# Projected softplus-weighted attention, pooling, gated convolution and windowed softmax attention

A Trainium2 kernel in raw Bass, and a series of changes to it. Each change is traced through the code, then its result is given.

The kernel streams 104 weight blocks through two slots: ACT copies each block's high part, Pool subtracts to get the low part, and PE accumulates the projection into PSUM banks 0 and 1, which DVE scales out. Four passes of `pair` run 24 attention units each, with scores in banks 2 to 5, outputs in bank 6 and turned values in bank 7; the softplus, exponential and running-sum steps alternate between ACT and DVE. Later stages do memory attention, pooling, a gated convolution over eight chunks, and windowed softmax attention over the heads in groups. All ordering is by hand: every hand-over has a counting semaphore, and each engine waits for a count worked out from the loop index, held in a register inside `Fori` loops.

## The inputs

The reference program's inputs, by name, type and shape:

~~~text
x: float32 [1, 1024, 1024]
mem: float32 [1, 256, 1024]
norm_g: float32 [1, 1024]
w_in: float32 [1, 1024, 3072]
pool_w: float32 [1, 4, 64, 64]
pool_scale: float32 [1, 256]
mem_norm_g: float32 [1, 1024]
w_mem_kv: float32 [1, 1024, 512]
q_norm_g: float32 [1, 64]
k_norm_g: float32 [1, 64]
w_out: float32 [1, 1024, 1024]
ln_a_2: float32 [1, 1024]
w_in_a_2: float32 [1, 1024, 4096]
conv_a_2: float32 [1, 3, 1, 1024]
w_out_a_2: float32 [1, 1024, 1024]
ln_kv_2: float32 [1024]
w_kv_2: float32 [1024, 512]
k_norm_2: float32 [64]
ln_b_2: float32 [1, 1024]
w_in_b_2: float32 [1, 1024, 2048]
q_norm_2: float32 [1, 64]
sinks_2: float32 [1, 16]
w_out_b_2: float32 [1, 1024, 1024]
~~~

## The kernel

This version passes the check below. Parts that the changes do not touch are left out, as marked.

~~~python
import numpy as np
import concourse.bass as bass
from concourse import mybir
from contextlib import ExitStack
F32 = mybir.dt.float32
F32R = mybir.dt.float32r
U32 = mybir.dt.uint32
ACT = mybir.ActivationFunctionType
ALU = mybir.AluOpType
AX = mybir.AxisListType.X
P = 128
D = 1024
KC = D // P
S = 1024
HALF = 512
M = 256
EPS = 1e-6
KB = 1024
BASE = 16512
B_QKV0 = 0
B_PAIR = 3
B_LAST = 15
B_MEM = 19
B_GATE = 23
B_OUT1 = 28
B_CONV = 36
B_OUT2 = 68
B_KV = 76
B_Q2 = 80
B_OUT3 = 96
NBLK = 104
UNITS = 24
PAIRS = 4
GROUPS = 8
C_ID, C_BLK, C_PERM, C_ONES, C_LATE, C_WIN, C_ZERO, C_NU, C_NO, C_END = (
    0, 128, 256, 384, 512, 640, 896, 1024, 1152, 1280)
V_G1, V_GM, V_GA, V_GKV, V_GB, V_CONV, V_PS, V_QG, V_KG, V_QG2, V_KG2, V_SINK, V_CNT, V_INV, V_EPS, V_END = (
    0, 8, 16, 24, 32, 40, 64, 66, 67, 68, 69, 70, 86, 118, 120, 128)
def unit(n):
    hd, u = divmod(n % UNITS, 12)
    half, j = (0, 3 - u) if u < 4 else (1, 11 - u)
    return hd, half, j, max(0, P * j - HALF * half), u in (0, 4), u in (3, 11), P * j >= HALF * half
def before(i, n, lag):
    if isinstance(i, int):
        return UNITS * i + n - lag
    return UNITS * i + max(n - lag, 1)
def reused(ip, hd):
    if isinstance(ip, int):
        return UNITS * (ip - 1) + 12 * hd + 12
    return UNITS * ip + (12 * hd - 12 or 1)
def count(n, what):
    return sum(what(unit(m)) for m in range(n + 1))
def diagonals(n):
    return count(n, lambda u: u[6])
def carries(n):
    return count(n, lambda u: not u[4])
def passes(n):
    return count(n, lambda u: not u[5])
def raw_block(ip):
    return 0 if isinstance(ip, int) and ip == 0 else 4 * ip - 1
def acc_count(half, b, late=False):
    return b + 1 - 4 * (half == 1 and late)
def chunk(t, c, cols=slice(None), rows=slice(None)):
    if isinstance(c, int):
        return t[rows, c, cols]
    return t[rows, bass.ds(c, 1), cols].rearrange("p o n -> p (o n)")
class Chain:
    def __init__(self, eng, sem, i, per):
        self.eng, self.sem, self.i, self.per, self.n = eng, sem, i, per, 0
    def link(self, ins):
        self.n += 1
        ins.then_inc(self.sem, 1)
        self.eng.wait_ge(self.sem, self.i * self.per + self.n)
def build(nc, xT, memT, wall, poolw, consts, vecs, rope, out, x2d, kd):
    ctx = ExitStack()
    with ctx:
        ctx.enter_context(nc.sbuf_tensor("arena", [P, 53120], F32))
        def at(name, kb, shape, dt):
            return nc.alloc_sbuf_tensor_at(name, [P] + shape, dt, offset=BASE + int(kb * KB))
        def sem(name):
            return ctx.enter_context(nc.semaphore(name))
# ... lines 82 to 140 left out
        ps = ctx.enter_context(nc.psum_tensor("ps", [P, 8, HALF], F32))
# ... lines 142 to 149 left out
        def sig(name):
            if name not in sems:
                sems[name] = ctx.enter_context(nc.semaphore(name))
            return sems[name]
# ... lines 154 to 175 left out
        def group_tokens(g):
            if isinstance(g, int):
                return vtok[:, :, g, :]
            return vtok[:, :, bass.ds(g, 1), :].rearrange("p j o d -> p (j o) d")
        def wait(eng, s, v):
            if not isinstance(v, int) or v > 0:
                eng.wait_ge(s, v)
        def apart(eng):
            eng.sem_inc(sig("apart"), 1)
        def block_done(eng, b, late=False, single=False):
            if single:
                wait(eng, acc_ready[0], b + 1)
            else:
                wait(eng, acc_ready[1], acc_count(1, b, late))
        def block_read(eng, b, late=False, single=False):
            wait(eng, acc_free[0], b + 1)
            if not single:
                wait(eng, acc_free[1], acc_count(1, b, late))
# ... lines 194 to 209 left out
        def _(pool):
            with pool.Fori(0, NBLK // 2) as i:
                for s in range(2):
                    pool.wait_ge(w_hi, 2 * i + s + 1)
                    pool.tensor_tensor(wlo[:, s, :, :], wraw[:, s, :, :], whi.bitcast(F32)[:, s, :, :],
                                       ALU.subtract).then_inc(w_lo, 1)
        @block.scalar
        def _(sc):
            def weight_hi(b, slot, rnd, late=False, single=False):
                sc.wait_ge(w_in[slot], 16 * (rnd + 1))
                block_done(sc, b - 2, late, single)
                sc.activation(whi[:, slot, :, :], wraw[:, slot, :, :], ACT.Copy).then_inc(w_hi, 1)
            def stack_hi(ip, hd):
                own, oth = slice(64 * hd, 64 * hd + 64), slice(64 - 64 * hd, 128 - 64 * hd)
                block_read(sc, raw_block(ip) + 1)
                wait(sc, z_ready, reused(ip, hd))
                sc.activation(qh[hd][own, :], qraw[own, :], ACT.Copy, scale=0.125)
                sc.activation(qh[hd][oth, :], qraw[own, :], ACT.Copy, scale=0.125)
                sc.activation(kst[hd][own, :], kraw[own, :], ACT.Copy).then_inc(qk_hi, 1)
            def values_hi(ip, hd):
                sc.wait_ge(vt_ready, 2 * ip + hd + 1)
                wait(sc, pv_done, reused(ip, hd))
                sc.activation(vst[hd][:, :, 0:64], ps[:, 7, :].rearrange("p (j d) -> p j d", d=64),
                              ACT.Copy).then_inc(v_hi, 1)
            def softplus(i, n):
                _, _, _, c0, _, _, _ = unit(n)
                un = UNITS * i + n
                z, e = ps[:, 2 + n % 4, c0:], sp[:, n % 3, c0:]
                sc.wait_ge(z_ready, un + 1)
                wait(sc, l_free, before(i, n, 2))
                sc.activation(e, z, ACT.Abs).then_inc(sp_step, 1)
                sc.wait_ge(sp_step, 2 * un + 1)
                sc.activation(e, e, ACT.Exp, scale=-1.0).then_inc(sp_step, 1)
                sc.wait_ge(sp_step, 2 * un + 2)
                sc.activation(e, e, ACT.Ln, bias=1.0).then_inc(sp_ready, 1)
            def weights_exp(i, n):
                _, _, _, c0, _, _, _ = unit(n)
                un = UNITS * i + n
                sc.wait_ge(ur_done, un + 1)
                wait(sc, a_split, before(i, n, 1))
                sc.activation(af[:, n % 2, c0:], ps[:, 2 + n % 4, c0:], ACT.Exp).then_inc(a_exp, 1)
            def output_low(i, n):
                hd, half = unit(n)[0:2]
                sc.wait_ge(pv_done, UNITS * i + n + 1)
                sc.activation(ytmp[0:64, :], ps[64:128, 6, :], ACT.Copy).then_inc(y_low, 1)
            def norm(index, src, dst, width, scale, log, done, count):
                sc.activation(dst, src, ACT.Ln, bias=vec[:, V_EPS:V_EPS + 1], scale=scale).then_inc(log, 1)
                sc.wait_ge(log, count)
                sc.activation(dst, dst, ACT.Exp, scale=-0.5).then_inc(done, 1)
            def gate(g, src, b, late):
                block_read(sc, b, late)
                sc.activation(src, src, ACT.Silu).then_inc(gate_act, 1)
            def softmax_exp(n, sink, t, sm):
                sc.wait_ge(m_ready, n + 1)
                for q in range(4):
                    ins = sc.activation(t[q], t[q], ACT.Exp, bias=sm[:, 0, q:q + 1], accum_out=sm[:, 1, q:q + 1])
                if sink:
                    ins = sc.activation(sm[:, 2, :], sm[:, 2, :], ACT.Exp)
                ins.then_inc(e_ready, 1)
            def probs_hi(n, dst, src):
                sc.wait_ge(pt_ready, n + 1)
                wait(sc, o_ready, n)
                sc.activation(dst, src, ACT.Copy).then_inc(pt_hi, 1)
            def attended_low(n, dst):
                sc.wait_ge(o_ready, n + 1)
                wait(sc, o_done, n)
                sc.activation(dst, ps[64:128, 6, :], ACT.Copy).then_inc(o_low, 1)
# ... lines 277 to 294 left out
            def pair(i, last):
                for n in range(UNITS):
                    if n % 6 == 0:
                        weight_hi(B_PAIR + 4 * i + n // 6 + 1, (n // 6) % 2, 2 * i + 2 + n // 12)
                    if n + 2 < UNITS or not last:
                        softplus(i, n + 2)
                    if n + 1 < UNITS or not last:
                        weights_exp(i, n + 1)
                    if n == 0:
                        stack_hi(i, 1)
                    if n == 3:
                        values_hi(i, 1)
                    if n == 14 and not last:
                        stack_hi(i + 1, 0)
                    if n == 21 and not last:
                        values_hi(i + 1, 0)
                    if unit(n)[5]:
                        output_low(i, n)
                    if last and n in (13, 19):
                        gate(n // 6 - 2, kraw[:, :], B_LAST + n // 6 - 1, False)
                        sc.preload_act_table_set("natural_log_exp_and_others")
            with sc.Fori(0, PAIRS - 1) as i:
                pair(i, False)
            pair(PAIRS - 1, True)
            gate(2, kraw[:, :], B_LAST + 3, False)
            sc.preload_act_table_set("natural_log_exp_and_others")
            sc.wait_ge(y_done, 4 * PAIRS + 1)
            sc.wait_ge(gate_done, 3)
            sc.dma_start(mx[:, :, :], memT).then_inc(sig("mem_in"), 16)
            sc.wait_ge(sig("pw_zero"), 1)
            for g in range(4):
                own = slice(64 * (g % 2), 64 * (g % 2) + 64)
                sc.dma_start(pw[own, g // 2, own], poolw[g]).then_inc(sig("pw_in"), 16)
            weight_hi(20, 0, 10)
            sc.wait_ge(sig("mem_in"), 16)
            for k in range(KC):
# ... lines 331 to 385 left out
            sc.dma_start(xs[:, :, :], xT).then_inc(sig("x1_in"), 16)
            def out_block(c, b, rnd, s, split, gain, base):
                weight_hi(b + 2, s, rnd, late=True)
                block_read(sc, b, True)
                apart(sc)
                if split:
                    sc.activation(chunk(h1h, c), chunk(xs, c), ACT.Copy,
                                  scale=vec[:, bass.ds(gain + c, 1)]).then_inc(h_hi, 1)
                wait(sc, sq_used, base + c)
                apart(sc)
                sc.activation(sqx[:, :], chunk(xs, c), ACT.Square).then_inc(sq_ready, 1)
            sc.preload_act_table_set("natural_log_exp_and_others")
            sc.wait_ge(h_lo, 2 * KC)
            with sc.Fori(0, KC // 2) as i:
                for s in range(2):
                    out_block(2 * i + s, B_OUT1 + 2 * i + s, B_OUT1 // 2 + i + 1, s, True, V_GA, KC)
            sc.wait_ge(nrm_ready, 2)
            norm(4, ps[:, 2:4, :].rearrange("p a b -> p (a b)"), rbc[:, :], S, 1.0 / D, r_log, r_ready, 7)
            with sc.Fori(0, KC) as c:
                for m in range(4):
                    b = B_CONV + 4 * c + m
                    weight_hi(b + 2, m % 2, B_CONV // 2 + 2 * c + m // 2 + 1, late=True)
                sc.wait_ge(sig("cz_raw"), c + 1)
                sc.activation(ctm[:, :], ctm[:, :], ACT.Silu).then_inc(sig("cz_act"), 1)
                sc.wait_ge(sig("cy_ready"), c + 1)
                apart(sc)
                sc.activation(chunk(h0h, c), cy[:, :], ACT.Copy).then_inc(h_hi, 1)
            sc.preload_act_table_set("natural_log_exp_and_others")
            with sc.Fori(0, KC // 2) as i:
                for s in range(2):
                    out_block(2 * i + s, B_OUT2 + 2 * i + s, B_OUT2 // 2 + i + 1, s, True, V_GKV, 2 * KC)
                    sc.dma_start(chunk(x2d, 2 * i + s), chunk(xs, 2 * i + s))\
                        .then_inc(sig("x2_out"), 16)
            sc.wait_ge(nrm_ready, 3)
            norm(5, ps[:, 2:4, :].rearrange("p a b -> p (a b)"), rbc[:, :], S, 1.0 / D, r_log, r_ready, 8)
# ... lines 421 to 440 left out
                head_norm(k2[:, c, :], c, 0)
            sc.wait_ge(sig("rot_done"), 2)
            sc.dma_start(kd.rearrange("(c p) t -> p c t", p=P), k2[:, :, :]).then_inc(sig("k_out"), 16)
            for q in range(4):
                sc.wait_ge(sig("v2_turned"), q + 1)
                sc.activation(vtok[:, 2 * q:2 * q + 2, :, :].rearrange("p j g d -> p (j g d)"),
                              ps[:, 4 + q % 2, :], ACT.Copy).then_inc(sig("v2_copied"), 1)
            sc.wait_ge(sig("k_out"), 16)
            def group_hi(g):
                sc.wait_ge(sig("kd_used"), g + 1)
                for p in range(2):
                    sc.dma_start(kdup[64 * p:64 * p + 64, :],
                                 kd[bass.ds(64 * g, 64), :]).then_inc(sig("k_in"), 16)
                wait(sc, s_ready, GROUPS * g + GROUPS)
                sc.wait_ge(sig("k_in"), 32 * g + 32)
                sc.activation(kdh[:, :], kdup[:, :], ACT.Copy).then_inc(sig("kg_hi"), 1)
                for q in range(4):
                    own = slice(64 * (q % 2), 64 * (q % 2) + 64)
                    sc.wait_ge(sig("rot_done"), 2 * g + q // 2 + 3)
                    ins = sc.activation(q2s[q][own, :], qro[own, q // 2, :], ACT.Copy)
                ins.then_inc(sig("qg_hi"), 1)
                wait(sc, o_ready, GROUPS * g + GROUPS)
                apart(sc)
                sc.activation(vs2[:, :, 0:64], group_tokens(g), ACT.Copy).then_inc(sig("vg_hi"), 1)
            def q_block(g, b, m):
                block_read(sc, b, True)
                head_norm(qro[:, m, :], 2 + 2 * g + m, 2 * g)
            def z_block(b, k):
                sc.wait_ge(sig("z_raw"), k + 1)
                sc.activation(tq[:, :], tq[:, :], ACT.Silu).then_inc(sig("z_act"), 1)
# ... lines 471 to 481 left out
            def attend(g, last):
                group_hi(g)
                for n in range(-2, GROUPS):
                    G = GROUPS * (g + 1) + n
                    if n + 2 < GROUPS:
                        k0 = P if n + 2 == 0 else 0
                        softmax_exp(G + 2, True, [st[:, q, k0:] for q in range(4)], sm2)
                    if 0 <= n + 1 < GROUPS:
                        k0 = 1 if n + 1 == 0 else 0
                        probs_hi(G + 1, p2h[:, k0:, :], ps[:, 4 + k0:6, :])
                    if n >= 0:
                        attended_low(G, y2t[0:64, :])
                    if not last and n in (2, 4, 6, 7):
                        proj_act(g + 1, (2, 4, 6, 7).index(n))
# ... lines 496 to 510 left out
        def _(ve):
            chain = [0]
            def link(ins):
                chain[0] += 1
                ins.then_inc(sig("dve_chain"), 1)
                ve.wait_ge(sig("dve_chain"), chain[0])
            def read_scaled(dst, b, half, r, late=False, single=False):
                width = M if single else HALF
                ve.wait_ge(acc_ready[half], acc_count(half, b, late))
                ve.tensor_tensor(dst, ps[:, half, 0:width], r, ALU.mult).then_inc(acc_free[half], 1)
            def halves(half):
                return slice(HALF * half, HALF * half + HALF)
            def stack_lo(ip, hd):
                own, oth = slice(64 * hd, 64 * hd + 64), slice(64 - 64 * hd, 128 - 64 * hd)
                ve.wait_ge(qk_hi, 2 * ip + hd + 1)
                ve.scalar_tensor_tensor(ql[hd][own, :], qraw[own, :], 0.125, qh[hd].bitcast(F32)[own, :],
                                        ALU.mult, ALU.subtract)
                ve.tensor_tensor(kst[hd][oth, :], kraw[own, :], kst[hd].bitcast(F32)[own, :],
                                 ALU.subtract).then_inc(qk_stack, 1)
            def values_lo(ip, hd):
                ve.wait_ge(v_hi, 2 * ip + hd + 1)
                ve.tensor_tensor(vst[hd][:, :, 64:128], ps[:, 7, :].rearrange("p (j d) -> p j d", d=64),
                                 vst[hd].bitcast(F32)[:, :, 0:64], ALU.subtract).then_inc(v_stack, 1)
            def softplus_split(i, n):
                _, _, _, c0, _, _, diag = unit(n)
                un = UNITS * i + n
                e = sp[:, n % 3, c0:]
                ve.wait_ge(sp_ready, un + 1)
                ins = ve.scalar_tensor_tensor(e, ps[:, 2 + n % 4, c0:], 0.0, e, ALU.max, ALU.add)
                if diag:
                    ins.then_inc(l_bare, 1)
                    ve.wait_ge(l_bare, 16 * i + diagonals(n))
                    apart(ve)
                    ins = ve.copy_predicated(sp[:, n % 3, c0:c0 + P], late, zero)
                ins.then_inc(l_masked, 1)
                ve.wait_ge(l_masked, un + 1)
                wait(ve, ur_done, un - 1)
                ve.tensor_copy(lhi[:, n % 2, c0:], e).then_inc(l_top, 1)
                ve.wait_ge(l_top, un + 1)
                ve.tensor_tensor(llo[:, n % 2, c0:], e, lhi.bitcast(F32)[:, n % 2, c0:], ALU.subtract)\
                    .then_inc(l_ready, 1)
            def weights_split(i, n):
                _, _, _, c0, _, _, diag = unit(n)
                un = UNITS * i + n
                a = af[:, n % 2, c0:]
                ve.wait_ge(a_exp, un + 1)
                if diag:
                    apart(ve)
                    ve.copy_predicated(af[:, n % 2, c0:c0 + P], late, zero).then_inc(a_masked, 1)
                    ve.wait_ge(a_masked, 16 * i + diagonals(n))
                wait(ve, pv_done, before(i, n, 1))
                ve.tensor_copy(ahi[:, n % 2, c0:], a).then_inc(a_top, 1)
                ve.wait_ge(a_top, un + 1)
                ve.tensor_tensor(alo[:, n % 2, c0:], a, ahi.bitcast(F32)[:, n % 2, c0:], ALU.subtract)\
                    .then_inc(a_split, 1)
            def carry(i, n):
                _, _, _, c0, _, last, _ = unit(n)
                un = UNITS * i + n
                wait(ve, l_free, un)
                if last:
                    ve.memset(rs[:, :], 0.0).then_inc(l_free, 1)
                    return
                ve.tensor_tensor(rs[:, c0:], rs[:, c0:], sp[:, n % 3, c0:], ALU.add).then_inc(l_free, 1)
                ve.wait_ge(l_free, un + 1)
                ve.wait_ge(ur_done, un + 1)
                ve.tensor_copy(rhi[:, c0:], rs[:, c0:]).then_inc(r_top, 1)
                ve.wait_ge(r_top, 20 * i + passes(n))
                ve.tensor_tensor(rlo[:, c0:], rs[:, c0:], rhi.bitcast(F32)[:, c0:], ALU.subtract)\
                    .then_inc(r_split, 1)
            def output_sum(i, n):
                hd, half = unit(n)[0:2]
                ve.wait_ge(y_low, 2 * (2 * i + hd) + half + 1)
                ve.tensor_tensor(chunk(ybuf, 4 + i, halves(half), slice(64 * hd, 64 * hd + 64)),
                                 ps[0:64, 6, :], ytmp[0:64, :], ALU.add).then_inc(y_done, 1)
            def gate_read(g, tmp, b, half, late):
                wait(ve, gate_done, g)
                read_scaled(tmp[:, halves(half)], b, half, rbc[:, halves(half)], late)
            def gate_apply(g, tmp, chunk):
                ve.wait_ge(gate_act, g + 1)
                ve.tensor_tensor(ybuf[:, chunk, :], ybuf[:, chunk, :], tmp[:, :], ALU.mult).then_inc(gate_done, 1)
# ... lines 591 to 601 left out
                else:
                    ve.wait_ge(sq_used, k)
                    ins = ve.tensor_tensor(ss0[:, :], ss0[:, :], sq0[:, k % 2, :], ALU.add)
                ins.then_inc(sq_used, 1)
            ve.wait_ge(sq_used, KC)
            ve.wait_ge(r_ready, 1)
            for b, dst in enumerate((qraw, kraw, vraw)):
                for half in range(2):
                    read_scaled(dst[:, halves(half)], b, half, rbc[:, halves(half)])
            ve.sem_inc(y_done, 1)
            stack_lo(0, 0)
            values_lo(0, 0)
            ve.memset(rs[:, :], 0.0).then_inc(sig("rs_zero"), 1)
            ve.wait_ge(sig("rs_zero"), 1)
            softplus_split(0, 0)
            softplus_split(0, 1)
            weights_split(0, 0)
            carry(0, 0)
            def pair(i, last):
                for n in range(UNITS):
                    if n + 2 < UNITS or not last:
                        softplus_split(i, n + 2)
                    if n + 1 < UNITS or not last:
                        weights_split(i, n + 1)
                        carry(i, n + 1)
                    if n == 1:
                        stack_lo(i, 1)
                    if n == 4:
                        values_lo(i, 1)
                    if n == 15 and not last:
                        stack_lo(i + 1, 0)
                    if n == 22 and not last:
                        values_lo(i + 1, 0)
                    if unit(n)[5]:
                        output_sum(i, n)
                    if n % 3 == 2 and n % 6 == 5 or n % 6 == 3:
                        m, half = n // 6, int(n % 6 == 5)
                        b = B_PAIR + 4 * i + m
                        if not last and m < 3:
                            if m < 2:
                                ve.wait_ge(qk_hi, 2 * i + 2)
                            else:
                                ve.wait_ge(vt_ready, 2 * i + 2)
                            read_scaled((qraw, kraw, vraw)[m][:, halves(half)], b, half, rbc[:, halves(half)])
                        elif not last:
                            read_scaled(chunk(ybuf, i, halves(half)), b, half, rbc[:, halves(half)])
                        elif m == 0:
                            read_scaled(ybuf[:, 3, halves(half)], b, half, rbc[:, halves(half)])
                        else:
                            gate_read(m - 1, kraw, b, half, False)
                    if last and n in (14, 20):
                        gate_apply(n // 6 - 2, kraw, 4 + n // 6 - 2)
            with ve.Fori(0, PAIRS - 1) as i:
                pair(i, False)
            pair(PAIRS - 1, True)
            gate_apply(2, kraw, 6)
            ve.wait_ge(y_done, 4 * PAIRS + 1)
            link(ve.memset(pw[:, :, :], 0.0))
            ve.memset(pp[0][:, 0:16], 0.0).then_inc(sig("pw_zero"), 1)
            ve.wait_ge(sig("pw_zero"), 1)
            link(ve.memset(pp[1][:, 0:16], 0.0))
            for c in range(2):
                u = ybuf[:, c, :]
                link(ve.tensor_copy(pp[0][:, 16:], u))
                if c:
                    for a, lag in ((0, 1), (1, 2)):
                        link(ve.tensor_tensor(pp[1 - a][:, 16:], pp[a][:, 16:], pp[a][:, 16 - lag:16 + S - lag], ALU.add))
                lag = 1 if c == 0 else 4
                link(ve.tensor_tensor(pp[1][:, 16:], pp[0][:, 16:], pp[0][:, 16 - lag:16 + S - lag], ALU.add))
                link(ve.tensor_tensor(pp[0][64:128, 16:], pp[1][64:128, 16:],
                                      pp[1][64:128, 16 - 2 * lag:16 + S - 2 * lag], ALU.add))
                link(ve.tensor_copy(pp[0][0:64, 16:], pp[1][0:64, 16:]))
                link(ve.tensor_tensor(pp[1][:, 16:32], pp[0][:, 16:32],
                                      vec[:, V_CNT + 16 * c:V_CNT + 16 * c + 16], ALU.mult))
                link(ve.tensor_scalar(pp[1][:, 32:], pp[0][:, 32:], vec[:, V_INV + c:V_INV + c + 1], None, ALU.mult))
                link(ve.tensor_tensor(ybuf[:, c, :], pp[1][:, 16:], u, ALU.subtract))
            ve.sem_inc(sig("pooled"), 1)
            for k in range(KC):
                ve.wait_ge(sig("mh_hi"), k + 1)
# ... lines 681 to 724 left out
            def softmax_max(n, t, sm, mask, nsinks, free):
# ... lines 726 to 735 left out
                ve.wait_ge(s_free, n + 1)
                ve.tensor_reduce(sm[:, 0, :], t, AX, ALU.max, negate=True).then_inc(max_ready, 1)
                ve.wait_ge(max_ready, n + 1)
                if mask is None:
# ... lines 740 to 754 left out
            def probs_lo(n, dst, hi, src):
                ve.wait_ge(pt_hi, n + 1)
                ve.tensor_tensor(dst, src, hi, ALU.subtract).then_inc(pt_lo, 1)
# ... lines 758 to 778 left out
            def y_split_lo(c, base):
                ve.wait_ge(h_hi, base + c + 1)
                ve.tensor_tensor(h0l[:, c, :], ybuf[:, c, :], h0h.bitcast(F32)[:, c, :], ALU.subtract).then_inc(h_lo, 1)
# ... lines 782 to 799 left out
                    out_block(2 * i + s, B_OUT1 + 2 * i + s, V_GA, 2 * KC, KC)
            ve.wait_ge(r_ready, 2)
            link(ve.memset(cv[:, 0:2], 0.0))
            with ve.Fori(0, KC) as c:
                cc = Chain(ve, sig("conv_chain"), c, 7)
                w = [vec[:, bass.ds(V_CONV + 3 * c + t, 1)] for t in range(3)]
                b = B_CONV + 4 * c
                for half in range(2):
                    read_scaled(cv[:, 2 + HALF * half:2 + HALF * half + HALF], b, half, rbc[:, halves(half)], True)
                for half in range(2):
                    read_scaled(ctm[:, halves(half)], b + 1, half, rbc[:, halves(half)], True)
                ve.wait_ge(acc_free[1], acc_count(1, b + 1, True))
                cc.link(ve.tensor_tensor(cv[:, 2:], cv[:, 2:], ctm[:, :], ALU.mult))
                cc.link(ve.tensor_scalar(cy[:, :], cv[:, 0:S], w[0], None, ALU.mult))
                cc.link(ve.scalar_tensor_tensor(cy[:, :], cv[:, 1:S + 1], w[1], cy[:, :], ALU.mult, ALU.add))
                cc.link(ve.scalar_tensor_tensor(cy[:, :], cv[:, 2:S + 2], w[2], cy[:, :], ALU.mult, ALU.add))
                for half in range(2):
                    read_scaled(ctm[:, halves(half)], b + 2, half, rbc[:, halves(half)], True)
                ve.wait_ge(acc_free[1], acc_count(1, b + 2, True))
# ... lines 819 to 821 left out
                ve.wait_ge(acc_free[1], acc_count(1, b + 3, True))
                ve.sem_inc(sig("cz_raw"), 1)
                ve.wait_ge(sig("cz_act"), c + 1)
                cc.link(ve.tensor_tensor(cy[:, :], cy[:, :], ctm[:, :], ALU.mult))
                ve.sem_inc(sig("cy_ready"), 1)
                ve.wait_ge(h_hi, 3 * KC + c + 1)
                cc.link(ve.tensor_tensor(chunk(h0l, c), cy[:, :], chunk(h0h.bitcast(F32), c),
                                         ALU.subtract))
                ve.sem_inc(h_lo, 1)
                assert cc.n == cc.per
            link(ve.memset(ssx[:, :], 0.0))
            with ve.Fori(0, KC // 2) as i:
                for s in range(2):
                    out_block(2 * i + s, B_OUT2 + 2 * i + s, V_GKV, 4 * KC, 2 * KC)
            for k in range(KC):
                ve.wait_ge(h_hi, 5 * KC + k + 1)
                ve.scalar_tensor_tensor(h0l[:, k, :], xs[:, k, :], vec[:, V_GB + k:V_GB + k + 1],
                                        h0h.bitcast(F32)[:, k, :], ALU.mult, ALU.subtract).then_inc(h_lo, 1)
            ve.wait_ge(r_ready, 3)
# ... lines 841 to 846 left out
            def rotate(x, k, gain, rc):
                ve.wait_ge(sig("hn_r"), k + 1)
                rc(ve.scalar_tensor_tensor(x, x, gain, tq[:, :], ALU.mult, ALU.mult))
                ve.sem_inc(sig("hn_norm"), 1)
                for half in range(2):
                    ve.wait_ge(sig("turned"), 2 * k + half + 1)
                    rc(ve.tensor_tensor(tq[:, halves(half)], ps[:, 7, :], rtab[:, 1, halves(half)], ALU.mult))
                    ve.sem_inc(sig("turn_used"), 1)
                rc(ve.tensor_tensor(x, x, rtab[:, 0, :], ALU.mult))
                rc(ve.tensor_tensor(x, x, tq[:, :], ALU.add))
                ve.sem_inc(sig("rot_done"), 1)
            ve.wait_ge(sig("rope_in"), 16)
            for c in range(2):
                rotate(k2[:, c, :], c, vec[:, V_KG2:V_KG2 + 1], link)
            def group_lo(g, rc):
                ve.wait_ge(sig("kg_hi"), g + 1)
                rc(ve.tensor_tensor(kdl[:, :], kdup[:, :], kdh.bitcast(F32)[:, :], ALU.subtract))
                ve.sem_inc(sig("kd_used"), 1)
                ve.wait_ge(sig("qg_hi"), g + 1)
                for q in range(4):
# ... lines 867 to 873 left out
            def proj_dve(g, m, rc):
                b = B_Q2 + 4 * g + m
                if m < 2:
                    wait(ve, sig("qk2_stack"), g)
                    for half in range(2):
                        read_scaled(qro[:, m, halves(half)], b, half, rbc[:, halves(half)], True)
                    ve.wait_ge(acc_free[1], acc_count(1, b, True))
                    rotate(qro[:, m, :], 2 + 2 * g + m, vec[:, V_QG2:V_QG2 + 1], rc)
                else:
                    k = 2 * g + m - 2
                    for half in range(2):
                        read_scaled(tq[:, halves(half)], b, half, rbc[:, halves(half)], True)
                    ve.wait_ge(acc_free[1], acc_count(1, b, True))
                    ve.sem_inc(sig("z_raw"), 1)
                    ve.wait_ge(sig("z_act"), k + 1)
                    rc(ve.tensor_copy(chunk(ybuf, 2 * g + m - 2), tq[:, :]))
                    ve.sem_inc(sig("z_done"), 1)
            link(ve.tensor_scalar(vec[:, V_QG2:V_QG2 + 1], vec[:, V_QG2:V_QG2 + 1], 0.125, None, ALU.mult))
            ve.wait_ge(sig("k_out"), 16)
            ve.sem_inc(sig("kd_used"), 1)
            for m in range(4):
                proj_dve(0, m, link)
            def attend(g, last, rc):
                group_lo(g, rc)
                for n in range(-2, GROUPS):
                    G = GROUPS * (g + 1) + n
                    if n + 2 < GROUPS:
                        k0 = P if n + 2 == 0 else 0
                        softmax_max(G + 2, st[:, :, k0:], sm2, win, nsink_p[:, bass.ds(4 * g, 4)], G + 2)
                    if 0 <= n + 1 < GROUPS:
                        k0 = 1 if n + 1 == 0 else 0
                        probs_lo(G + 1, p2l[:, k0:, :], p2h.bitcast(F32)[:, k0:, :], ps[:, 4 + k0:6, :])
                    if n >= 0:
                        ve.wait_ge(o_low, G + 1)
                        for p in range(2):
                            ins = ve.tensor_tensor(
                                y2a[64 * p:64 * p + 64, :, :],
                                ps[0:64, 6, :].rearrange("d (c p t) -> d p c t", c=2, p=2)[:, p],
                                y2t[0:64, :].rearrange("d (c p t) -> d p c t", c=2, p=2)[:, p], ALU.add)
                        ins.then_inc(o_done, 1)
                        ve.wait_ge(o_done, G + 1)
                        dst = ybuf[:, bass.ds(2 * g, 2), P * n:P * n + P]
                        ve.tensor_tensor(dst, dst, y2a[:, :, :], ALU.mult).then_inc(sig("gated"), 1)
                        ve.wait_ge(sig("gated"), G + 1 - GROUPS)
                    if n + 2 < GROUPS:
                        k0 = P if n + 2 == 0 else 0
                        softmax_norm(G + 2, st[:, :, k0:], sm2, True)
                    if not last and n in (2, 4, 6, 7):
                        proj_dve(g + 1, (2, 4, 6, 7).index(n), rc)
            with ve.Fori(0, 3) as g:
# ... lines 924 to 936 left out
        def _(pe):
            def project(b, slot, hi, lo, first, last, late=False, single=False, chunks=None):
                width = M if single else HALF
                for step in range(first, last):
# ... lines 941 to 943 left out
                    if k == 0:
                        wait(pe, acc_free[half], acc_count(half, b, late) - 1)
                    if chunks is not None and half == 0:
                        pe.wait_ge(chunks[0], chunks[1] + k + 1)
                    cols = slice(width * half, width * half + width)
# ... lines 949 to 954 left out
            def norm_sum(src, first_bank):
                for half in range(2):
                    ins = pe.matmul(ps[:, first_bank + half, :], ones, src[:, HALF * half:HALF * half + HALF],
                                    start=True, stop=True)
                ins.then_inc(nrm_ready, 1)
            def scores(i, n):
                hd, half, j, c0, first, _, _ = unit(n)
                un = UNITS * i + n
                own = slice(64 * hd, 64 * hd + 64)
                if n % 12 == 0:
                    pe.wait_ge(qk_stack, 2 * i + n // 12 + 1)
                wait(pe, a_exp, before(i, n, 3))
                z, cols, keys = ps[:, 2 + n % 4, c0:], slice(HALF * half + c0, HALF * half + HALF), slice(P * j, P * j + P)
                pe.matmul(z, kst[hd][:, keys], qh[hd][:, cols], start=True, stop=False, skip_group_check=True)
                pe.matmul(z, kst[hd][own, keys], ql[hd][own, cols], start=False, stop=False,
                          skip_group_check=True).then_inc(z_ready, 1)
            def subtract_softplus(i, n):
                _, _, _, c0, first, _, _ = unit(n)
                un = UNITS * i + n
                pe.wait_ge(l_ready, un + 1)
                z = ps[:, 2 + n % 4, c0:]
                pe.matmul(z, negu[:, :], lhi[:, n % 2, c0:], start=False, stop=False, skip_group_check=True)
                ins = pe.matmul(z, negu[:, :], llo[:, n % 2, c0:], start=False, stop=first, skip_group_check=True)
                if not first:
                    c1 = unit(n - 1)[3]
                    z = ps[:, 2 + n % 4, c1:]
                    pe.wait_ge(r_split, 20 * i + carries(n))
                    pe.matmul(z, nego[:, :], rhi[:, c1:], start=False, stop=False, skip_group_check=True)
                    ins = pe.matmul(z, nego[:, :], rlo[:, c1:], start=False, stop=True, skip_group_check=True)
                ins.then_inc(ur_done, 1)
            def attend_values(i, n):
                hd, half, j, c0, first, last, _ = unit(n)
                un = UNITS * i + n
                pe.wait_ge(a_split, un + 1)
                if n % 12 == 0:
                    pe.wait_ge(v_stack, 2 * i + hd + 1)
                if first:
                    pe.wait_ge(y_done, 2 * (2 * i + hd) + half + 1)
                y = ps[:, 6, c0:]
                pe.matmul(y, vst[hd][:, j, :], ahi[:, n % 2, c0:], start=first, stop=False, skip_group_check=True)
                pe.matmul(y, vst[hd][:, j, :], alo[:, n % 2, c0:], start=False, stop=last,
                          skip_group_check=True).then_inc(pv_done, 1)
            def turn_values(ip, hd):
                block_read(pe, raw_block(ip) + 2)
                wait(pe, v_stack, 2 * ip + hd)
                apart(pe)
                own = slice(64 * hd, 64 * hd + 64)
                for j in range(8):
                    ins = pe.transpose(ps[:, 7, 64 * j:64 * j + 64], vraw[own, P * j:P * j + P], ident[own, own])
                ins.then_inc(vt_ready, 1)
# ... lines 1005 to 1017 left out
            def pair(i, last):
                for n in range(UNITS):
                    if n == 1:
                        turn_values(i, 1)
                    if n + 2 < UNITS or not last:
                        scores(i, n + 2)
                    m = n // 6
                    project(B_PAIR + 4 * i + m, (m + 1) % 2, h0h, h0l, cuts[n % 6], cuts[n % 6 + 1])
                    if n + 1 < UNITS or not last:
                        subtract_softplus(i, n + 1)
                    attend_values(i, n)
                    if n == 20 and not last:
                        turn_values(i + 1, 0)
# ... lines 1031 to 1080 left out
            def group_values(n, values, hi, lo, k0):
                pe.wait_ge(pt_lo, n + 1)
                wait(pe, o_done, n)
                for kb in range(k0, 2):
                    pe.matmul(ps[:, 6, :], values(kb), hi[:, kb, :], start=(kb == k0), stop=False)
                    ins = pe.matmul(ps[:, 6, :], values(kb), lo[:, kb, :], start=False, stop=(kb == 1))
                ins.then_inc(o_ready, 1)
# ... lines 1088 to 1130 left out
            def head_sums(k):
                pe.wait_ge(sig("hn_sq"), k + 1)
                for half in range(2):
                    wait(pe, sig("hn_log"), 2 * k + half)
                    wait(pe, sig("turn_used"), 2 * k)
                    pe.matmul(ps[:, 7, :], blkones, tq[:, HALF * half:HALF * half + HALF], start=True,
                              stop=True).then_inc(sig("hn_sum"), 1)
            def partners(k, x):
                pe.wait_ge(sig("hn_norm"), k + 1)
                for half in range(2):
                    wait(pe, sig("turn_used"), 2 * k + half)
                    pe.matmul(ps[:, 7, :], perm, x[:, HALF * half:HALF * half + HALF], start=True,
                              stop=True).then_inc(sig("turned"), 1)
# ... lines 1144 to 1162 left out
            def attend(g, last):
                pe.wait_ge(sig("qk2_stack"), g + 1)
                for n in range(-2, GROUPS):
                    G = GROUPS * (g + 1) + n
                    if n + 2 < GROUPS:
                        b = n + 2
                        k0, keys = (P, slice(0, P)) if b == 0 else (0, slice(P * b - P, P * b + P))
                        group_scores(G + 2, lambda q: q2s[q][:, P * b:P * b + P], (kdh[:, keys], kdl[:, keys]), k0)
                    if 0 <= n + 1 < GROUPS:
                        k0 = 1 if n + 1 == 0 else 0
                        group_turn(G + 1, st[:, :, P * k0:], k0)
                    if n >= 0:
                        if n == 0:
                            pe.wait_ge(sig("v2_stack"), g + 1)
                        group_values(G, lambda kb: vs2[:, n - 1 + kb, :], p2h, p2l, 1 if n == 0 else 0)
                    if not last and n >= 0:
                        for m, a, z in plan[n]:
                            project(B_Q2 + 4 * (g + 1) + m, m % 2, h0h, h0l, a, z, late=True)
                            if z == 16 and m < 2:
                                head_sums(2 + 2 * (g + 1) + m)
                                partners(2 + 2 * (g + 1) + m, qro[:, m, :])
# ... lines 1184 to 1187 left out
_NAMES = ["norm_g", "mem_norm_g", "ln_a_2", "ln_kv_2", "ln_b_2"]
# ... lines 1189 to 1208 left out
def _blocks(w):
    w = np.asarray(w).reshape(KC, P, -1, P)
    return w.transpose(2, 1, 0, 3).reshape(-1, P, D)
def _chunks(v):
    return np.asarray(v).reshape(-1, P).T
def kernel(**inputs):
# ... lines 1215 to 1254 left out
    args = [nc.dram_tensor(k, v.shape, f32, kind="ExternalInput").ap() for k, v in arrays.items()]
    out = nc.dram_tensor("out", (P, KC, S), f32, kind="ExternalOutput").ap()
    x2d = nc.dram_tensor("x2_scratch", (P, KC, S), f32, kind="Internal").ap()
    kd = nc.dram_tensor("key_scratch", (2 * P, S), f32, kind="Internal").ap()
# ... lines 1259 to 1262 left out
~~~

## The check

Each version is built for the chip and then run in the instruction-level simulator with its race detector on. The run must end, and the outputs must be finite and agree with the reference within bounds. A version can fail by a data race (a PSUM bank conflict among them), a semaphore race, a deadlock, NaN or inf, wrong values, a read of memory that it has not written, or a refusal by the build. The simulator fills memory that was never written with NaN and refuses most reads of bytes that still belong to an earlier tile.

## Change 1, to the kernel above

~~~diff
--- before.py
+++ after.py
@@ -222,13 +222,13 @@
             def stack_hi(ip, hd):
                 own, oth = slice(64 * hd, 64 * hd + 64), slice(64 - 64 * hd, 128 - 64 * hd)
                 block_read(sc, raw_block(ip) + 1)
-                wait(sc, z_ready, reused(ip, hd))
+                wait(sc, z_ready, UNITS * (ip - 1) + 12 * hd + 12)
                 sc.activation(qh[hd][own, :], qraw[own, :], ACT.Copy, scale=0.125)
                 sc.activation(qh[hd][oth, :], qraw[own, :], ACT.Copy, scale=0.125)
                 sc.activation(kst[hd][own, :], kraw[own, :], ACT.Copy).then_inc(qk_hi, 1)
             def values_hi(ip, hd):
                 sc.wait_ge(vt_ready, 2 * ip + hd + 1)
-                wait(sc, pv_done, reused(ip, hd))
+                wait(sc, pv_done, UNITS * (ip - 1) + 12 * hd + 12)
                 sc.activation(vst[hd][:, :, 0:64], ps[:, 7, :].rearrange("p (j d) -> p j d", d=64),
                               ACT.Copy).then_inc(v_hi, 1)
             def softplus(i, n):
@@ -236,7 +236,7 @@
                 un = UNITS * i + n
                 z, e = ps[:, 2 + n % 4, c0:], sp[:, n % 3, c0:]
                 sc.wait_ge(z_ready, un + 1)
-                wait(sc, l_free, before(i, n, 2))
+                wait(sc, l_free, un - 2)
                 sc.activation(e, z, ACT.Abs).then_inc(sp_step, 1)
                 sc.wait_ge(sp_step, 2 * un + 1)
                 sc.activation(e, e, ACT.Exp, scale=-1.0).then_inc(sp_step, 1)
@@ -246,11 +246,12 @@
                 _, _, _, c0, _, _, _ = unit(n)
                 un = UNITS * i + n
                 sc.wait_ge(ur_done, un + 1)
-                wait(sc, a_split, before(i, n, 1))
+                wait(sc, a_split, un - 1)
                 sc.activation(af[:, n % 2, c0:], ps[:, 2 + n % 4, c0:], ACT.Exp).then_inc(a_exp, 1)
             def output_low(i, n):
                 hd, half = unit(n)[0:2]
                 sc.wait_ge(pv_done, UNITS * i + n + 1)
+                wait(sc, y_done, 2 * (2 * i + hd) + half)
                 sc.activation(ytmp[0:64, :], ps[64:128, 6, :], ACT.Copy).then_inc(y_low, 1)
             def norm(index, src, dst, width, scale, log, done, count):
                 sc.activation(dst, src, ACT.Ln, bias=vec[:, V_EPS:V_EPS + 1], scale=scale).then_inc(log, 1)
@@ -318,7 +319,7 @@
             pair(PAIRS - 1, True)
             gate(2, kraw[:, :], B_LAST + 3, False)
             sc.preload_act_table_set("natural_log_exp_and_others")
-            sc.wait_ge(y_done, 4 * PAIRS + 1)
+            sc.wait_ge(y_done, 4 * PAIRS)
             sc.wait_ge(gate_done, 3)
             sc.dma_start(mx[:, :, :], memT).then_inc(sig("mem_in"), 16)
             sc.wait_ge(sig("pw_zero"), 1)
@@ -447,7 +448,8 @@
                               ps[:, 4 + q % 2, :], ACT.Copy).then_inc(sig("v2_copied"), 1)
             sc.wait_ge(sig("k_out"), 16)
             def group_hi(g):
-                sc.wait_ge(sig("kd_used"), g + 1)
+                if not isinstance(g, int) or g > 0:
+                    sc.wait_ge(sig("kd_used"), g)
                 for p in range(2):
                     sc.dma_start(kdup[64 * p:64 * p + 64, :],
                                  kd[bass.ds(64 * g, 64), :]).then_inc(sig("k_in"), 16)
@@ -558,7 +560,7 @@
                     apart(ve)
                     ve.copy_predicated(af[:, n % 2, c0:c0 + P], late, zero).then_inc(a_masked, 1)
                     ve.wait_ge(a_masked, 16 * i + diagonals(n))
-                wait(ve, pv_done, before(i, n, 1))
+                wait(ve, pv_done, un - 1)
                 ve.tensor_copy(ahi[:, n % 2, c0:], a).then_inc(a_top, 1)
                 ve.wait_ge(a_top, un + 1)
                 ve.tensor_tensor(alo[:, n % 2, c0:], a, ahi.bitcast(F32)[:, n % 2, c0:], ALU.subtract)\
@@ -608,7 +610,6 @@
             for b, dst in enumerate((qraw, kraw, vraw)):
                 for half in range(2):
                     read_scaled(dst[:, halves(half)], b, half, rbc[:, halves(half)])
-            ve.sem_inc(y_done, 1)
             stack_lo(0, 0)
             values_lo(0, 0)
             ve.memset(rs[:, :], 0.0).then_inc(sig("rs_zero"), 1)
@@ -655,7 +656,7 @@
                 pair(i, False)
             pair(PAIRS - 1, True)
             gate_apply(2, kraw, 6)
-            ve.wait_ge(y_done, 4 * PAIRS + 1)
+            ve.wait_ge(y_done, 4 * PAIRS)
             link(ve.memset(pw[:, :, :], 0.0))
             ve.memset(pp[0][:, 0:16], 0.0).then_inc(sig("pw_zero"), 1)
             ve.wait_ge(sig("pw_zero"), 1)
@@ -806,6 +807,7 @@
                 b = B_CONV + 4 * c
                 for half in range(2):
                     read_scaled(cv[:, 2 + HALF * half:2 + HALF * half + HALF], b, half, rbc[:, halves(half)], True)
+                ve.wait_ge(sig("cy_split"), c)
                 for half in range(2):
                     read_scaled(ctm[:, halves(half)], b + 1, half, rbc[:, halves(half)], True)
                 ve.wait_ge(acc_free[1], acc_count(1, b + 1, True))
@@ -828,6 +830,7 @@
                 cc.link(ve.tensor_tensor(chunk(h0l, c), cy[:, :], chunk(h0h.bitcast(F32), c),
                                          ALU.subtract))
                 ve.sem_inc(h_lo, 1)
+                ve.sem_inc(sig("cy_split"), 1)
                 assert cc.n == cc.per
             link(ve.memset(ssx[:, :], 0.0))
             with ve.Fori(0, KC // 2) as i:
@@ -890,7 +893,6 @@
                     ve.sem_inc(sig("z_done"), 1)
             link(ve.tensor_scalar(vec[:, V_QG2:V_QG2 + 1], vec[:, V_QG2:V_QG2 + 1], 0.125, None, ALU.mult))
             ve.wait_ge(sig("k_out"), 16)
-            ve.sem_inc(sig("kd_used"), 1)
             for m in range(4):
                 proj_dve(0, m, link)
             def attend(g, last, rc):
@@ -963,7 +965,7 @@
                 own = slice(64 * hd, 64 * hd + 64)
                 if n % 12 == 0:
                     pe.wait_ge(qk_stack, 2 * i + n // 12 + 1)
-                wait(pe, a_exp, before(i, n, 3))
+                wait(pe, a_exp, UNITS * i + max(n - 3, 0))
                 z, cols, keys = ps[:, 2 + n % 4, c0:], slice(HALF * half + c0, HALF * half + HALF), slice(P * j, P * j + P)
                 pe.matmul(z, kst[hd][:, keys], qh[hd][:, cols], start=True, stop=False, skip_group_check=True)
                 pe.matmul(z, kst[hd][own, keys], ql[hd][own, cols], start=False, stop=False,
@@ -989,7 +991,7 @@
                 if n % 12 == 0:
                     pe.wait_ge(v_stack, 2 * i + hd + 1)
                 if first:
-                    pe.wait_ge(y_done, 2 * (2 * i + hd) + half + 1)
+                    wait(pe, y_done, 2 * (2 * i + hd) + half)
                 y = ps[:, 6, c0:]
                 pe.matmul(y, vst[hd][:, j, :], ahi[:, n % 2, c0:], start=first, stop=False, skip_group_check=True)
                 pe.matmul(y, vst[hd][:, j, :], alo[:, n % 2, c0:], start=False, stop=last,
~~~

This change rewrites several reuse waits as plain unit counts, removes the initial increments of y_done and kd_used with matching shifts in their waits, and adds a y_done wait and a cy_split semaphore. Two things are to be checked: whether register-held bounds that equal zero in a loop's first pass are accepted and pass at once, and whether every y_done and kd_used wait matches the new counts.

The register bounds that start at zero are `UNITS * (ip - 1) + 12 * hd + 12` at hd 1, `un - 2` at n = 2, `un - 1` at n = 1, `UNITS * i + max(n - 3, 0)` at n = 2 and 3, `2 * (2 * i + hd) + half` for the first output, and the plain counters c and g. None goes below zero: `stack_hi(i + 1, 0)` gives 24i + 12. `wait` emits `wait_ge` for any bound that is not an int, and a count starting at zero is already at least zero, so each passes at once. In later passes the bounds still cover each slot's previous tenant: unit un - 3 in sp, un - 2 in af and ahi, un - 4 in the score banks, and head hd of pair ip - 1 in qh, kst and vst.

`output_sum` raises y_done at n = 3, 11, 15 and 23, sixteen times in all. Output k waits for k in `attend_values` before restarting bank 6, and in `output_low` before overwriting ytmp, so output k - 1 has been read. Both closing waits ask for 16.

`group_lo` raises kd_used once per group after reading kdup, and `group_hi(g)` asks for g, so group g - 1 is read. Group 0 stands behind `sc.wait_ge(sig("k_out"), 16)`. cy_split rises once per pass, and pass c asks for c.

Verdict: it passes the check.

Result: the version passed the check.

## Change 2, on top of change 1

~~~diff
--- before.py
+++ after.py
@@ -40,14 +40,6 @@
     hd, u = divmod(n % UNITS, 12)
     half, j = (0, 3 - u) if u < 4 else (1, 11 - u)
     return hd, half, j, max(0, P * j - HALF * half), u in (0, 4), u in (3, 11), P * j >= HALF * half
-def before(i, n, lag):
-    if isinstance(i, int):
-        return UNITS * i + n - lag
-    return UNITS * i + max(n - lag, 1)
-def reused(ip, hd):
-    if isinstance(ip, int):
-        return UNITS * (ip - 1) + 12 * hd + 12
-    return UNITS * ip + (12 * hd - 12 or 1)
 def count(n, what):
     return sum(what(unit(m)) for m in range(n + 1))
 def diagonals(n):
@@ -393,7 +385,6 @@
                     sc.activation(chunk(h1h, c), chunk(xs, c), ACT.Copy,
                                   scale=vec[:, bass.ds(gain + c, 1)]).then_inc(h_hi, 1)
                 wait(sc, sq_used, base + c)
-                apart(sc)
                 sc.activation(sqx[:, :], chunk(xs, c), ACT.Square).then_inc(sq_ready, 1)
             sc.preload_act_table_set("natural_log_exp_and_others")
             sc.wait_ge(h_lo, 2 * KC)
@@ -409,7 +400,6 @@
                 sc.wait_ge(sig("cz_raw"), c + 1)
                 sc.activation(ctm[:, :], ctm[:, :], ACT.Silu).then_inc(sig("cz_act"), 1)
                 sc.wait_ge(sig("cy_ready"), c + 1)
-                apart(sc)
                 sc.activation(chunk(h0h, c), cy[:, :], ACT.Copy).then_inc(h_hi, 1)
             sc.preload_act_table_set("natural_log_exp_and_others")
             with sc.Fori(0, KC // 2) as i:
~~~

This change deletes the helpers before and reused, and removes the apart(sc) calls ahead of the sqx activation in out_block and the h0h activation in the convolution loop. Two things are to be checked: whether no remaining code calls before or reused, and whether those two activations still build and run only after their sq_used and cy_ready waits with no instruction between.

The printed calls of `before` stood in `softplus`, `weights_exp`, `weights_split` and `scores`, and those of `reused` in `stack_hi` and `values_hi`. In the version it starts from, these six waits carry their bounds written out, such as `un - 2` and `UNITS * (ip - 1) + 12 * hd + 12`. The helpers only computed a bound, so deleting them takes no instruction out of any engine's stream.

`apart(sc)` is one `eng.sem_inc(sig("apart"), 1)`. Without it, `wait(sc, sq_used, base + c)` stands directly ahead of the Square into sqx, and `sc.wait_ge(sig("cy_ready"), c + 1)` directly ahead of the copy into `chunk(h0h, c)`. The kernel already builds a register bound followed at once by register-addressed operands: `ve.wait_ge(h_hi, 3 * KC + c + 1)` precedes the subtraction into `chunk(h0l, c)`.

Each wait still holds the Scalar engine's stream ahead of its activation. DVE raises cy_ready only after `cc.link` has waited for the multiply into cy, so the copy reads a finished cy, and the Square keeps its bound on sq_used.

Verdict: it passes the check.

Result: the version passed the check.

## Change 3, to the kernel above

~~~diff
--- before.py
+++ after.py
@@ -236,7 +236,7 @@
                 un = UNITS * i + n
                 z, e = ps[:, 2 + n % 4, c0:], sp[:, n % 3, c0:]
                 sc.wait_ge(z_ready, un + 1)
-                wait(sc, l_free, before(i, n, 2))
+                wait(sc, l_free, un - 2)
                 sc.activation(e, z, ACT.Abs).then_inc(sp_step, 1)
                 sc.wait_ge(sp_step, 2 * un + 1)
                 sc.activation(e, e, ACT.Exp, scale=-1.0).then_inc(sp_step, 1)
@@ -246,7 +246,7 @@
                 _, _, _, c0, _, _, _ = unit(n)
                 un = UNITS * i + n
                 sc.wait_ge(ur_done, un + 1)
-                wait(sc, a_split, before(i, n, 1))
+                wait(sc, a_split, un - 1)
                 sc.activation(af[:, n % 2, c0:], ps[:, 2 + n % 4, c0:], ACT.Exp).then_inc(a_exp, 1)
             def output_low(i, n):
                 hd, half = unit(n)[0:2]
~~~

This change replaces the before(...) bounds in softplus and weights_exp with un - 2 on l_free and un - 1 on a_split. Two things are to be checked: whether each bound covers the last reader of the sp or af slot about to be overwritten, and whether a register-held bound that equals zero in the first pass of the Fori loop is accepted and passes at once.

`softplus` writes slot n % 3 of sp, and 24 is a multiple of 3, so the slot's previous tenant is unit un - 3. On DVE, `softplus_split` and then `carry` use that tenant, and `carry` raises l_free once per unit. A count of un - 2 means `carry` has finished units 0 to un - 3. Where `carry` only clears rs, it still follows `weights_split` of the same unit, whose a_exp wait leads back through ur_done to l_ready. `weights_exp` writes slot n % 2 of af, whose previous tenant is un - 2. `weights_split` raises a_split with its last read of af, so un - 1 covers that tenant.

The bounds change only where i is a loop register: n = 2 in `softplus` and n = 1 in `weights_exp`, where 24i replaces 24i + 1. At i = 1 both previous tenants are unit 23, and a count of 24 covers it. At i = 0 the two units are the first tenants of sp slot 2 and af slot 1. `wait` emits `wait_ge` for a register bound, and a count starting at zero meets a bound of zero.

Verdict: it passes the check.

Result: the version passed the check.

## Change 4, to the kernel above

~~~diff
--- before.py
+++ after.py
@@ -222,13 +222,13 @@
             def stack_hi(ip, hd):
                 own, oth = slice(64 * hd, 64 * hd + 64), slice(64 - 64 * hd, 128 - 64 * hd)
                 block_read(sc, raw_block(ip) + 1)
-                wait(sc, z_ready, reused(ip, hd))
+                wait(sc, z_ready, UNITS * (ip - 1) + 12 * hd + 12)
                 sc.activation(qh[hd][own, :], qraw[own, :], ACT.Copy, scale=0.125)
                 sc.activation(qh[hd][oth, :], qraw[own, :], ACT.Copy, scale=0.125)
                 sc.activation(kst[hd][own, :], kraw[own, :], ACT.Copy).then_inc(qk_hi, 1)
             def values_hi(ip, hd):
                 sc.wait_ge(vt_ready, 2 * ip + hd + 1)
-                wait(sc, pv_done, reused(ip, hd))
+                wait(sc, pv_done, UNITS * (ip - 1) + 12 * hd + 12)
                 sc.activation(vst[hd][:, :, 0:64], ps[:, 7, :].rearrange("p (j d) -> p j d", d=64),
                               ACT.Copy).then_inc(v_hi, 1)
             def softplus(i, n):
~~~

This change replaces reused(ip, hd) in the z_ready wait of stack_hi and the pv_done wait of values_hi with UNITS * (ip - 1) + 12 * hd + 12. Two things are to be checked: whether the bound covers the last matmul reading the qh, kst and vst buffers being overwritten, and whether its register form is accepted when ip is zero and the bound for hd 1 is zero.

In `scores`, unit n reads `qh[hd]` and `kst[hd]` with hd 0 for units 0 to 11 of a pair and hd 1 for units 12 to 23, and its second matmul raises z_ready once. Pair ip - 1 therefore finishes with head hd at a count of 24(ip - 1) + 12 hd + 12, which is the new bound. `attend_values` reads `vst[hd]` over the same units and raises pv_done on its second matmul, so the same number serves `values_hi`. The Trainium skill's page "TensorE: Matmul & The Clock Gate" states that matmuls complete in program order, so each count also covers the unit's first matmul.

With a register, `reused` gave 24ip - 12 for hd 0, which equals the new form; `stack_hi(i + 1, 0)` and `values_hi(i + 1, 0)` ask for 24i + 12. For hd 1 the bound goes from 24ip + 1 to 24ip. At ip = 0 that is zero: no earlier pair has used the hd 1 buffers, `wait` emits `wait_ge` for the register, and a count starting at zero meets it at once. No register bound falls below zero.

Verdict: it passes the check.

Result: the version passed the check.

## Change 5, to the kernel above

~~~diff
--- before.py
+++ after.py
@@ -251,6 +251,7 @@
             def output_low(i, n):
                 hd, half = unit(n)[0:2]
                 sc.wait_ge(pv_done, UNITS * i + n + 1)
+                wait(sc, y_done, 2 * (2 * i + hd) + half)
                 sc.activation(ytmp[0:64, :], ps[64:128, 6, :], ACT.Copy).then_inc(y_low, 1)
             def norm(index, src, dst, width, scale, log, done, count):
                 sc.activation(dst, src, ACT.Ln, bias=vec[:, V_EPS:V_EPS + 1], scale=scale).then_inc(log, 1)
@@ -318,7 +319,7 @@
             pair(PAIRS - 1, True)
             gate(2, kraw[:, :], B_LAST + 3, False)
             sc.preload_act_table_set("natural_log_exp_and_others")
-            sc.wait_ge(y_done, 4 * PAIRS + 1)
+            sc.wait_ge(y_done, 4 * PAIRS)
             sc.wait_ge(gate_done, 3)
             sc.dma_start(mx[:, :, :], memT).then_inc(sig("mem_in"), 16)
             sc.wait_ge(sig("pw_zero"), 1)
@@ -447,7 +448,8 @@
                               ps[:, 4 + q % 2, :], ACT.Copy).then_inc(sig("v2_copied"), 1)
             sc.wait_ge(sig("k_out"), 16)
             def group_hi(g):
-                sc.wait_ge(sig("kd_used"), g + 1)
+                if not isinstance(g, int) or g > 0:
+                    sc.wait_ge(sig("kd_used"), g)
                 for p in range(2):
                     sc.dma_start(kdup[64 * p:64 * p + 64, :],
                                  kd[bass.ds(64 * g, 64), :]).then_inc(sig("k_in"), 16)
~~~

This change adds a y_done wait to output_low, lowers the Scalar engine's y_done wait before the memT load by one, and makes group_hi wait for kd_used at g, leaving the wait out for an int zero. Two things are to be checked: whether the load into mx is still ordered behind the last output_sum, and whether kdup is overwritten only after group_lo has read the previous group.

The initial `ve.sem_inc(y_done, 1)` stays, so y_done reaches 16 with the fifteenth `output_sum`. The next line, `sc.wait_ge(gate_done, 3)`, also precedes the load. Its third increment comes from `gate_apply(2, kraw, 6)`, which DVE issues behind the sixteenth sum at n = 23. The Trainium skill's page "PSUM — Partial Sum Buffer" calls the VectorE queue strict FIFO, so the load into mx follows that sum.

kd_used also keeps its initial increment and reaches g once `group_lo(g - 2)` is done, one group short. A second order covers the gap. In ACT's `attend(g - 1)`, `attended_low` at n = 1 waits for o_done at 8g + 1. DVE raises that count at n = 0 of its own `attend(g - 1)`, queued behind `group_lo`'s subtraction from kdup. The DMA into kdup stands behind that wait in ACT's stream. Group 0 has no predecessor and stands behind `sc.wait_ge(sig("k_out"), 16)`.

In `output_low`, output k asks y_done for k, while `attend_values` has already required k + 1 before the matmuls that its pv_done wait counts. The new wait holds back nothing.

Verdict: it passes the check.

Result: the version passed the check.
